# Fourier mixing stage: software-pipelining the channel and sequence transforms over the eight groups

A Trainium2 kernel in raw Bass, reviewed for correctness before it was run.

## The reference

~~~python
import math
import jax
import jax.numpy as jnp
from jax import lax
import numpy as np
D_MODEL = 1024
BATCH = 1
SEQ = 128
DEPTH = 2
DEC_BATCH = 1
DEC_SEQ = 512
PAST_LEN = 128
GRID_W = 64
POS_BASE = 10000.0
EPS = 1e-6
A_HEADS = 4
A_DK = 128
A_DV = 128
A_DIM = A_HEADS * A_DV
SHORT_CONV = 7
CHUNK = 64
B_CH = D_MODEL // 2
B_CONV = 31
MIX_WIDTH = A_DIM + B_CH
P_AB = 4 * A_DIM + 4 * A_HEADS + 2 * B_CH
C_GROUPS = 8
PEER_HEADS = 8
PEER_KEYS = 128
PEER_N = PEER_KEYS * PEER_KEYS
PEER_DK = 128
PEER_TOPK = 16
PEER_BLOCK = 128
kernel_name = 'hybrid_deltanet_conformer_fnet_peer_diffusion_step'
F32 = jnp.float32
def rmsnorm(x, g):
    xf = x.astype(F32)
    y = xf * lax.rsqrt(jnp.mean(xf * xf, axis=-1, keepdims=True) + EPS) * g.astype(F32)
    return y.astype(x.dtype)
def layernorm(x, g, b):
    xf = x.astype(F32)
    mu = jnp.mean(xf, axis=-1, keepdims=True)
    var = jnp.mean(jnp.square(xf - mu), axis=-1, keepdims=True)
    return ((xf - mu) * lax.rsqrt(var + EPS) * g.astype(F32) + b.astype(F32)).astype(x.dtype)
def l2norm(x):
    xf = x.astype(F32)
    return xf * lax.rsqrt(jnp.sum(xf * xf, axis=-1, keepdims=True) + EPS)
def depthwise_conv(x, w):
    k, ch = w.shape
    return lax.conv_general_dilated(x, w.astype(x.dtype)[:, None, :], window_strides=(1,),
                                    padding=[(k // 2, k // 2)],
                                    dimension_numbers=('NWC', 'WIO', 'NWC'),
                                    feature_group_count=ch)
def grid_pos_emb(n_tokens):
    rows = n_tokens // GRID_W
    r = jnp.repeat(jnp.arange(rows, dtype=F32), GRID_W)
    col = jnp.tile(jnp.arange(GRID_W, dtype=F32), rows)
    nf = D_MODEL // 4
    freqs = jnp.exp(-math.log(POS_BASE) * jnp.arange(nf, dtype=F32) / nf)
    ar = r[:, None] * freqs
    ac = col[:, None] * freqs
    return jnp.concatenate([jnp.sin(ar), jnp.cos(ar), jnp.sin(ac), jnp.cos(ac)], axis=-1)
def gated_delta_chunked(q, k, v, log_g, beta, s0):
    b, s, h, dk = q.shape
    dv = v.shape[-1]
    n = s // CHUNK
    def to_blocks(t):
        t = t.astype(F32).reshape(b, n, CHUNK, h, *t.shape[3:])
        return jnp.moveaxis(t, 3, 1)
    qb, kb, vb = to_blocks(q), to_blocks(k), to_blocks(v)
    lg, bt = to_blocks(log_g), to_blocks(beta)
    gam = jnp.cumsum(lg, axis=-1)
    idx = jnp.arange(CHUNK)
    incl = idx[:, None] >= idx[None, :]
    strict = idx[:, None] > idx[None, :]
    diff = gam[..., :, None] - gam[..., None, :]
    decay = jnp.where(incl, jnp.exp(jnp.where(incl, diff, 0.0)), 0.0)
    kk = jnp.einsum('bhntd,bhnid->bhnti', kb, kb)
    a_mat = jnp.where(strict, bt[..., :, None] * decay * kk, 0.0) + jnp.eye(CHUNK, dtype=F32)
    rhs = jnp.concatenate([kb * (bt * jnp.exp(gam))[..., None], vb * bt[..., None]], axis=-1)
    sol = lax.linalg.triangular_solve(a_mat, rhs, left_side=True, lower=True, unit_diagonal=True)
    w_blk, u_blk = sol[..., :dk], sol[..., dk:]
    p_blk = decay * jnp.einsum('bhntd,bhnid->bhnti', qb, kb)
    q_dec = qb * jnp.exp(gam)[..., None]
    k_dec = kb * jnp.exp(gam[..., -1:] - gam)[..., None]
    g_last = jnp.exp(gam[..., -1])
    def step(state, xs):
        w_c, u_c, p_c, q_c, k_c, g_c = xs
        u = u_c - jnp.einsum('bhcd,bhde->bhce', w_c, state)
        o = jnp.einsum('bhcd,bhde->bhce', q_c, state) + jnp.einsum('bhti,bhie->bhte', p_c, u)
        state = g_c[..., None, None] * state + jnp.einsum('bhcd,bhce->bhde', k_c, u)
        return state, o
    xs = tuple(jnp.moveaxis(t, 2, 0) for t in (w_blk, u_blk, p_blk, q_dec, k_dec, g_last))
    s_fin, o = lax.scan(step, s0.astype(F32), xs)
    o = jnp.transpose(o, (1, 0, 3, 2, 4)).reshape(b, s, h, dv)
    return o, s_fin
def delta_mixer(qkv, z, alpha, beta_raw, conv_w, a_log, dt_bias, norm_g, s0):
    b, s, _ = qkv.shape
    qkv = jax.nn.silu(depthwise_conv(qkv, conv_w))
    q, k, v = jnp.split(qkv, 3, axis=-1)
    q = l2norm(q.reshape(b, s, A_HEADS, A_DK)) * (A_DK ** -0.5)
    k = l2norm(k.reshape(b, s, A_HEADS, A_DK))
    v = v.reshape(b, s, A_HEADS, A_DV)
    beta = jax.nn.sigmoid(beta_raw.astype(F32)).reshape(b, s, 2, A_HEADS)
    alpha = alpha.astype(F32).reshape(b, s, 2, A_HEADS)
    log_g = -jnp.exp(a_log.astype(F32)) * jax.nn.softplus(alpha + dt_bias.astype(F32))
    o_f, s_f = gated_delta_chunked(q, k, v, log_g[:, :, 0], beta[:, :, 0], s0[:, 0])
    fl = lambda t: jnp.flip(t, axis=1)
    o_b, s_b = gated_delta_chunked(fl(q), fl(k), fl(v), fl(log_g[:, :, 1]), fl(beta[:, :, 1]), s0[:, 1])
    o = o_f + fl(o_b)
    o = (o * lax.rsqrt(jnp.mean(o * o, axis=-1, keepdims=True) + EPS) * norm_g.astype(F32)
         * jax.nn.silu(z.astype(F32).reshape(b, s, A_HEADS, A_DV)))
    return o.reshape(b, s, A_DIM).astype(qkv.dtype), jnp.stack([s_f, s_b], axis=1)
def conformer_conv(u, dw_w, dw_b, ln_g, ln_b):
    a, gt = jnp.split(u, 2, axis=-1)
    hh = a * jax.nn.sigmoid(gt)
    hh = depthwise_conv(hh, dw_w) + dw_b.astype(hh.dtype)
    return jax.nn.silu(layernorm(hh, ln_g, ln_b))
def fourier_mix(h):
    b, s, d = h.shape
    hg = h.astype(F32).reshape(b, s, C_GROUPS, d // C_GROUPS)
    f = jnp.fft.fft2(hg, axes=(1, 3), norm='ortho').real
    return f.reshape(b, s, d).astype(h.dtype)
def peer(h, wq, k1, k2, u_tab, v_tab):
    b, s, d = h.shape
    t = b * s
    x = h.reshape(t, d)
    q = (x @ wq).reshape(t, PEER_HEADS, 2, PEER_DK).astype(F32)
    s1 = jnp.einsum('thd,hnd->thn', q[:, :, 0], k1.astype(F32))
    s2 = jnp.einsum('thd,hnd->thn', q[:, :, 1], k2.astype(F32))
    v1, i1 = lax.top_k(s1, PEER_TOPK)
    v2, i2 = lax.top_k(s2, PEER_TOPK)
    cand = (v1[..., :, None] + v2[..., None, :]).reshape(t, PEER_HEADS, PEER_TOPK * PEER_TOPK)
    cidx = (i1[..., :, None] * PEER_KEYS + i2[..., None, :]).reshape(t, PEER_HEADS, PEER_TOPK * PEER_TOPK)
    sv, si = lax.top_k(cand, PEER_TOPK)
    eidx = jnp.take_along_axis(cidx, si, axis=-1)
    gates = jax.nn.softmax(sv, axis=-1).astype(h.dtype)
    nb = t // PEER_BLOCK
    def block(args):
        xb, eb, gb = args
        act = jax.nn.gelu(jnp.einsum('phkd,pd->phk', u_tab[eb], xb))
        return jnp.einsum('phk,phkd->pd', gb * act, v_tab[eb])
    out = lax.map(block, (x.reshape(nb, PEER_BLOCK, d),
                          eidx.reshape(nb, PEER_BLOCK, PEER_HEADS, PEER_TOPK),
                          gates.reshape(nb, PEER_BLOCK, PEER_HEADS, PEER_TOPK)))
    return out.reshape(b, s, d)
def trunk(x, cond, s0, prm):
    states = []
    for l in range(DEPTH):
        mod = (jax.nn.silu(cond) @ prm['ada_w'][l] + prm['ada_b'][l])[:, None, :]
        sh1, sc1, g1, sh2, sc2, g2 = jnp.split(mod, 6, axis=-1)
        h = rmsnorm(x, prm['norm1_g'][l]) * (1 + sc1) + sh1
        e = l // 2
        if l % 2 == 0:
            p = h @ prm['w_in_ab'][e]
            o4 = 4 * A_DIM
            o_a, st = delta_mixer(p[..., :3 * A_DIM], p[..., 3 * A_DIM:o4],
                                  p[..., o4:o4 + 2 * A_HEADS], p[..., o4 + 2 * A_HEADS:o4 + 4 * A_HEADS],
                                  prm['conv_qkv_w'][e], prm['a_log'][e], prm['dt_bias'][e],
                                  prm['delta_norm_g'][e], s0[:, e])
            o_b = conformer_conv(p[..., o4 + 4 * A_HEADS:], prm['conf_dw_w'][e], prm['conf_dw_b'][e],
                                 prm['conf_ln_g'][e], prm['conf_ln_b'][e])
            mix = jnp.concatenate([o_a, o_b], axis=-1) @ prm['w_out_ab'][e]
            states.append(st)
        else:
            mix = fourier_mix(h) @ prm['w_out_c'][e]
        x = x + g1 * mix
        h = rmsnorm(x, prm['norm2_g'][l]) * (1 + sc2) + sh2
        x = x + g2 * peer(h, prm['peer_wq'][l], prm['peer_k1'][l], prm['peer_k2'][l],
                          prm['peer_u'][l], prm['peer_v'][l])
    return rmsnorm(x, prm['final_norm_g']), jnp.stack(states, axis=1)
def setup_inputs(seed: int = 0) -> dict:
    key = jax.random.key(seed)
    ks = jax.random.split(key, 32)
    ne = (DEPTH + 1) // 2
    no = DEPTH // 2
    nrm = lambda i, shape, scale: jax.random.normal(ks[i], shape, F32) * scale
    dt = jnp.exp(jax.random.uniform(ks[12], (ne, 2, A_HEADS), F32, math.log(1e-3), math.log(0.1)))
    return {
        'x_prompt': nrm(0, (BATCH, SEQ, D_MODEL), 1.0),
        'x_sample': nrm(1, (DEC_BATCH, DEC_SEQ, D_MODEL), 1.0),
        'state_delta': nrm(2, (DEC_BATCH, ne, 2, A_HEADS, A_DK, A_DV), 0.1),
        'c': nrm(3, (DEC_BATCH, D_MODEL), 1.0),
        'c_ctx': nrm(4, (D_MODEL,), 1.0),
        'ada_w': nrm(5, (DEPTH, D_MODEL, 6 * D_MODEL), 0.5 * D_MODEL ** -0.5),
        'ada_b': nrm(6, (DEPTH, 6 * D_MODEL), 0.02),
        'norm1_g': 1.0 + nrm(7, (DEPTH, D_MODEL), 0.02),
        'norm2_g': 1.0 + nrm(8, (DEPTH, D_MODEL), 0.02),
        'w_in_ab': nrm(9, (ne, D_MODEL, P_AB), D_MODEL ** -0.5),
        'conv_qkv_w': nrm(10, (ne, SHORT_CONV, 3 * A_DIM), SHORT_CONV ** -0.5),
        'a_log': jnp.log(jax.random.uniform(ks[11], (ne, 2, A_HEADS), F32, 1.0, 16.0)),
        'dt_bias': dt + jnp.log(-jnp.expm1(-dt)),
        'delta_norm_g': 1.0 + nrm(13, (ne, A_DV), 0.02),
        'conf_dw_w': nrm(14, (ne, B_CONV, B_CH), B_CONV ** -0.5),
        'conf_dw_b': nrm(15, (ne, B_CH), 0.02),
        'conf_ln_g': 1.0 + nrm(16, (ne, B_CH), 0.02),
        'conf_ln_b': nrm(17, (ne, B_CH), 0.02),
        'w_out_ab': nrm(18, (ne, MIX_WIDTH, D_MODEL), MIX_WIDTH ** -0.5),
        'w_out_c': nrm(19, (no, D_MODEL, D_MODEL), D_MODEL ** -0.5),
        'peer_wq': nrm(20, (DEPTH, D_MODEL, PEER_HEADS * 2 * PEER_DK), D_MODEL ** -0.5),
        'peer_k1': nrm(21, (DEPTH, PEER_HEADS, PEER_KEYS, PEER_DK), PEER_DK ** -0.5),
        'peer_k2': nrm(22, (DEPTH, PEER_HEADS, PEER_KEYS, PEER_DK), PEER_DK ** -0.5),
        'peer_u': nrm(23, (DEPTH, PEER_N, D_MODEL), D_MODEL ** -0.5),
        'peer_v': nrm(24, (DEPTH, PEER_N, D_MODEL), 0.5),
        'final_norm_g': 1.0 + nrm(25, (D_MODEL,), 0.02),
    }
def reference(x_prompt, x_sample, state_delta, c, c_ctx, ada_w, ada_b, norm1_g, norm2_g,
              w_in_ab, conv_qkv_w, a_log, dt_bias, delta_norm_g, conf_dw_w, conf_dw_b,
              conf_ln_g, conf_ln_b, w_out_ab, w_out_c, peer_wq, peer_k1, peer_k2,
              peer_u, peer_v, final_norm_g):
    prm = {'ada_w': ada_w, 'ada_b': ada_b, 'norm1_g': norm1_g, 'norm2_g': norm2_g,
           'w_in_ab': w_in_ab, 'conv_qkv_w': conv_qkv_w, 'a_log': a_log, 'dt_bias': dt_bias,
           'delta_norm_g': delta_norm_g, 'conf_dw_w': conf_dw_w, 'conf_dw_b': conf_dw_b,
           'conf_ln_g': conf_ln_g, 'conf_ln_b': conf_ln_b, 'w_out_ab': w_out_ab,
           'w_out_c': w_out_c, 'peer_wq': peer_wq, 'peer_k1': peer_k1, 'peer_k2': peer_k2,
           'peer_u': peer_u, 'peer_v': peer_v, 'final_norm_g': final_norm_g}
    ne = (DEPTH + 1) // 2
    s0_ctx = jnp.zeros((x_prompt.shape[0], ne, 2, A_HEADS, A_DK, A_DV), x_prompt.dtype)
    y_prompt, ctx_states = trunk(x_prompt, c_ctx[None, :], s0_ctx, prm)
    new_state_delta = ctx_states.astype(x_prompt.dtype)
    xs = x_sample + grid_pos_emb(x_sample.shape[1]).astype(x_sample.dtype)[None]
    y_sample, _ = trunk(xs, c, state_delta, prm)
    return (y_prompt, y_sample, new_state_delta)
_drawn_inputs = setup_inputs
def setup_inputs(seed=0):
    import zlib
    import numpy as np
    out = dict(_drawn_inputs(seed))
    spreads = {}
    factors = {'state_delta': 5.589,
     'norm2_g': 19.276,
     'delta_norm_g': 75.809,
     'conf_dw_b': 5.543,
     'conf_ln_g': 74.504,
     'conf_ln_b': 75.687,
     'final_norm_g': 23.697}
    for name, (base, spread) in spreads.items():
        noise = np.random.default_rng([zlib.crc32(name.encode()), seed]).standard_normal(out[name].shape)
        drawn = base * np.exp(spread * noise) if base else spread * noise
        out[name] = jnp.asarray(drawn.astype(out[name].dtype))
    for name, factor in factors.items():
        out[name] = (out[name] * factor).astype(out[name].dtype)
    return out
~~~

## The kernel before

This version passed the check below.

Parts that the change does not touch are left out, as marked.

~~~python
from contextlib import ExitStack
import numpy as np
import concourse.bass as bass
from concourse import mybir
F32 = mybir.dt.float32
F32R = mybir.dt.float32r
U32 = mybir.dt.uint32
ALU = mybir.AluOpType
ACT = mybir.ActivationFunctionType
AX = mybir.AxisListType
P = 128
D = 1024
NC = D // P
S_CTX, S_DEC = 128, 512
T = S_CTX + S_DEC
TILES = T // P
SEGS = ((0, S_CTX), (S_CTX, T))
HALF = T // 2
PIECES = ((0, 0, S_CTX, 0), (0, S_CTX, HALF, 1), (1, HALF, T, 1))
DEPTH = 2
EPS = 1e-6
HEADS = 4
DK = 128
TAPS_A = 7
TAPS_B = 31
PAD_A = TAPS_A // 2
PAD_B = TAPS_B // 2
LEN_A = T + 3 * PAD_A
LEN_B = T + 3 * PAD_B
B_CH = D // 2
PEER_HEADS = 8
TOPK = 16
NSC = 2 * PEER_HEADS
GRID_W = 64
POS_BASE = 10000.0
LEVELS = 7
NEG = -3.0e38
class Sems:
    def __init__(self, nc, stage):
        self.nc, self.stage, self.taken = nc, stage, []
    def __call__(self, name):
        self.taken.append(self.nc.alloc_semaphore(f"{self.stage}_{name}"))
# ... lines 43 to 69 left out
def load_stage(nc, m, d):
    sm = Sems(nc, "load")
    loaded, added = sm("loaded"), sm("added")
    with nc.sbuf_tensor("pos", [P, NC, S_DEC], F32) as pos:
# ... lines 74 to 88 left out
SLAB = 512
SLABS = 6 * D // SLAB
WINDOW = 2 * (2 * SLABS - 1)
class Modulation:
    def __init__(self, nc, sm, es, m, d, l, first, count):
# ... lines 94 to 96 left out
        self.slab = es.enter_context(nc.sbuf_tensor(f"slab{l}{first}", [P, 2, NC, SLAB], F32))
        self.rows = es.enter_context(nc.sbuf_tensor(f"modrows{l}{first}", [P, SLAB], F32))
        self.sums = es.enter_context(nc.psum_tensor(f"modsums{l}{first}", [P, SLAB], F32))
        self.mod_ps = es.enter_context(nc.psum_tensor(f"modps{l}{first}", [P, SLAB // P, 2 * count], F32))
# ... lines 101 to 113 left out
    def take_rows(self, act):
        for s in self.used:
            act.wait_ge(s, self.count // 2)
        self.nc.scalar.copy(self.rows[0:2 * self.count, :], self.sums[0:2 * self.count, :]).then_inc(self.rows_ready, 1)
    def turn(self, pe):
        k = 2 * self.count
# ... lines 120 to 138 left out
def ada_stage(nc, m, d):
    sm = Sems(nc, "ada")
    cond_full, cleared, cond_ready = sm("cond_full"), sm("cleared"), sm("cond_ready")
    with ExitStack() as es:
        cond = es.enter_context(nc.sbuf_tensor("cond", [P, NC, 2], F32))
# ... lines 144 to 172 left out
def norm_stage(nc, m, tag, mul, add, out):
# ... lines 174 to 178 left out
    with nc.sbuf_tensor(tag + "sq", [P, 2, T], F32) as sq, nc.sbuf_tensor(tag + "var", [P, T], F32) as var, \
            nc.sbuf_tensor(tag + "rstd", [P, T], F32) as rstd, nc.sbuf_tensor(tag + "xn", [P, 2, T], F32) as xn, \
            nc.sbuf_tensor(tag + "h", [P, 2, T], F32) as h, \
            nc.psum_tensor(tag + "ssA", [P, 128], F32) as ssA, nc.psum_tensor(tag + "ssB", [P, 512], F32) as ssB:
        with nc.Block() as block:
            @block.scalar
            def _(act):
# ... lines 186 to 191 left out
                if not final:
                    for c in range(NC):
                        act.wait_ge(h_ready, 2 * (c + 1))
                        nc.scalar.copy(out[0][:, c, :], h[:, c % 2, :]).then_inc(hi_ready, 1)
            @block.tensor
            def _(pe):
                sum_of_squares(nc, pe, m["ones"], sq, sq_ready, sq_used, (ssA, ssB), NC)
            @block.vector
            def _(dve):
                st = Steps(dve, steps)
                dve.wait_ge(sq_used, NC)
                for (a, b), ps in zip(SEGS, (ssA, ssB)):
                    nc.vector.tensor_scalar(var[:, a:b], ps[:, 0:b - a], 1.0 / D, EPS, ALU.mult, ALU.add).then_inc(var_ready, 1)
                dve.wait_ge(std_ready, 1)
                st.link(nc.vector.reciprocal(var[:], rstd[:]))
# ... lines 207 to 220 left out
            else:
                @block.gpsimd
                def _(pool):
                    for c in range(NC):
                        pool.wait_ge(hi_ready, c + 1)
                        nc.gpsimd.tensor_tensor(out[1][:, c, :], h[:, c % 2, :], out[0][:, c, :].bitcast(F32),
                                                ALU.subtract).then_inc(h_used, 1)
                    pool.wait_ge(h_used, NC)
    sm.close()
# ... lines 230 to 232 left out
def run_ahead(eng, n_it, prepare, take):
# ... lines 234 to 241 left out
    take(n_it - 1, 1)
def block_products(nc, ps, j, whi, wlo, hi, lo, beside=()):
    beside, gap = list(beside), 2 * NC * 3 // max(len(beside), 1)
    for k in range(2):
# ... lines 246 to 254 left out
def project_stage(nc, tag, w_dram, nb, hi, lo, on_act, evacuate, store=None, beside=None):
# ... lines 256 to 261 left out
    with nc.sbuf_tensor(tag + "raw", [P, 2, NC * P], F32) as raw, nc.sbuf_tensor(tag + "whi", [P, 2, NC * P], F32R) as whi, \
            nc.sbuf_tensor(tag + "wlo", [P, 2, NC * P], F32R) as wlo, \
            nc.psum_tensor(tag + "ps0", [P, 2, 512], F32) as ps0, nc.psum_tensor(tag + "ps1", [P, 2, 512], F32) as ps1:
# ... lines 265 to 275 left out
        with nc.Block() as block:
# ... lines 277 to 288 left out
            def _(act):
                def split_hi(i, j):
                    act.wait_ge(raw_full[j], (i + 1) * 16)
                    act.wait_ge(mm_done[j], i + 1)
                    nc.scalar.copy(whi[:, j, :], raw[:, j, :]).then_inc(hi_done[j], 1)
                if on_act:
                    run_ahead(act, n_it, split_hi, lambda i, j: take(act, i, j))
# ... lines 296 to 302 left out
            def _(dve):
                def split_lo(i, j):
                    dve.wait_ge(hi_done[j], i + 1)
                    nc.vector.tensor_tensor(wlo[:, j, :], raw[:, j, :], whi[:, j, :].bitcast(F32), ALU.subtract).then_inc(split[j], 1)
                if on_act:
                    if other:
# ... lines 309 to 326 left out
def copy_out(nc, dst, first=0):
    def evacuate(n, j, ps):
        return nc.scalar.copy(halves(dst[:, bass.ds(n + first, 1), :].rearrange("p o t -> p (o t)")), ps[:, :, 0:HALF])
    return evacuate
def add_to_x(nc, m, gate):
    def evacuate(n, j, ps):
        for half, a, b, k in PIECES:
            x = m["xT"][:, bass.ds(n, 1), a:b].rearrange("p o t -> p (o t)")
# ... lines 335 to 339 left out
QUAD = 4
NQ = P // QUAD
QUADS = 5
STORES = 4
TILE_BLOCKS = 24
VEC_STEPS = 5 * NSC + 5 * PEER_HEADS + 13
def experts_in_stage(nc, m, tag, d, l, hi, lo, q_dram, a_dram, g_dram):
# ... lines 347 to 353 left out
    USES = TILE_BLOCKS // 2
    REST = P - TILES * TILE_BLOCKS
    with ExitStack() as es:
        sb = lambda n, shape, dt=F32: es.enter_context(nc.sbuf_tensor(tag + n, shape, dt))
# ... lines 358 to 375 left out
        psums = [es.enter_context(nc.psum_tensor(f"{tag}ps{j}", [P, 2, 512], F32)) for j in range(2)]
        bank = [es.enter_context(nc.psum_tensor(f"{tag}bank{k}", [P, QUAD, P], F32)) for k in range(4)]
# ... lines 378 to 434 left out
        def _(act):
            def split_hi(t, b):
                j, n = b % 2, b // 2
                act.wait_ge(raw_full[j], t * (16 * USES) + 16 * (n + 1))
                act.wait_ge(mm_done[j], t * USES + (n + 1))
                nc.scalar.copy(whi[:, j, :], raw[:, j, :]).then_inc(hi_done[j], 1)
            def take(t, b):
                j, n = b % 2, b // 2
# ... lines 443 to 449 left out
            with act.Fori(0, TILES) as t:
                for b in range(TILE_BLOCKS):
# ... lines 452 to 454 left out
                    for q in quads(b):
                        j, n = q % 2, q // 2
                        act.wait_ge(made[j], t * (NQ // 2) + (n + 2))
                        nc.scalar.copy(g[:, :, q * QUAD:(q + 1) * QUAD].rearrange("p i t -> p t i"), bank[j][:]).then_inc(taken[j], 1)
                    take(t, b)
                    if b == 0:
                        act.wait_ge(ready, t + 1)
                        act.wait_ge(scored, t + 2)
                        for k in range(4):
                            nc.scalar.copy(sc[:, k * 512:(k + 1) * 512], bank[k][:].rearrange("p a b -> p (a b)")).then_inc(s_taken, 1)
                    if b == 9:
                        act.wait_ge(exp_ready, t + 1)
                        nc.scalar.activation(ex[:], ex[:], ACT.Exp).then_inc(exp_done, 1)
                    if b == 12:
                        act.wait_ge(turned, t + 2)
                        nc.scalar.copy(tops[:], bank[2][:, 0:3, :]).then_inc(t_taken, 1)
                    if b == TILE_BLOCKS - STORES:
                        for j in range(2):
# ... lines 473 to 481 left out
            for j in range(2):
                act.wait_ge(stored[j], 16 * (P // 2 + 1))
            act.wait_ge(g_stored, (16 * STORES) * (TILES + 1))
        @block.vector
        def _(dve):
            v = nc.vector
            def split_lo(t, b):
                j = b % 2
                dve.wait_ge(hi_done[j], t * USES + (b // 2 + 1))
                v.tensor_tensor(wlo[:, j, :], raw[:, j, :], whi[:, j, :].bitcast(F32), ALU.subtract).then_inc(split[j], 1)
            def one_hots(t, q):
                j, n, t0 = q % 2, q // 2, q * QUAD
# ... lines 494 to 501 left out
            with dve.Fori(0, TILES) as t:
# ... lines 503 to 529 left out
                for b in range(TILE_BLOCKS):
# ... lines 531 to 549 left out
                    if b == 9:
                        st.wait()
                        v.tensor_tensor(ex[:], sv[:], sv[:, :, 0:1].to_broadcast([P, PEER_HEADS, TOPK]), ALU.subtract).then_inc(exp_ready, 1)
                        flat = si[:].rearrange("p h k -> p (h k)")
                        st.done(v.tensor_single_scalar(pick[:, 0, :], flat, 4, op=ALU.logical_shift_right))
# ... lines 555 to 569 left out
def experts_out_stage(nc, m, tag, v_dram, g_dram, a_dram, gate):
    sm = Sems(nc, tag)
    GRP = 4
    N_IT = P // (2 * GRP)
# ... lines 574 to 577 left out
    with ExitStack() as es:
        sb = lambda n, shape, dt=F32: es.enter_context(nc.sbuf_tensor(tag + n, shape, dt))
# ... lines 580 to 586 left out
        psums = [es.enter_context(nc.psum_tensor(f"{tag}ps{j}", [P, 2, 512], F32)) for j in range(2)]
# ... lines 588 to 600 left out
        def _(act):
            with act.Fori(0, N_IT) as i:
                for s in range(2 * GRP):
                    r, u = s % 2, i * GRP + s // 2
                    act.wait_ge(v_full[r], (u + 1) * 16)
                    act.wait_ge(chunk_done[s // GRP][1], i * (NC // 2) + 1)
                    nc.scalar.copy(vhi[:, s, :], raw[:, r, :]).then_inc(v_hi[r], 1)
                    act.wait_ge(w_ready[r], u + 2)
                    nc.scalar.copy(whi[:, s, :], w[:, r, :]).then_inc(w_hi[r], 1)
        @block.gpsimd
        def _(pool):
            with pool.Fori(0, N_IT) as i:
                for s in range(2 * GRP):
                    r, u = s % 2, i * GRP + s // 2
                    hold(pool, v_hi[r], u + 1)
                    nc.gpsimd.tensor_tensor(vlo[:, s, :], raw[:, r, :], vhi[:, s, :].bitcast(F32), ALU.subtract).then_inc(v_split[r], 1)
        @block.vector
        def _(dve):
            def prepare(i, s):
# ... lines 620 to 623 left out
                dve.wait_ge(w_hi[r], u + 1)
                nc.vector.tensor_tensor(wlo[:, s, :], w[:, r, :], whi[:, s, :].bitcast(F32), ALU.subtract).then_inc(w_split[r], 1)
            def evacuate(i, grp, c):
                j, n = c % 2, (i * 2 + grp) * (NC // 2) + c // 2
# ... lines 628 to 670 left out
IDENT, IOTA, INCL, NMATS = 0, 1, 2, 4
STRICT, LEVEL = 0, 2
NMASKS = LEVEL + 2 * LEVELS
# ... lines 674 to 685 left out
def decay_stage(nc, m, d, hi, lo, lg, beta, gcol):
# ... lines 687 to 689 left out
    K = 4 * HEADS
    with nc.sbuf_tensor("wab", [P, NC, 16], F32) as wab, nc.sbuf_tensor("wabhi", [P, NC, 16], F32R) as wabhi, \
            nc.sbuf_tensor("wablo", [P, NC, 16], F32R) as wablo, nc.sbuf_tensor("alog", [P, 2, 8], F32) as alog, \
            nc.sbuf_tensor("alpha", [P, TILES, 8], F32) as alpha, nc.sbuf_tensor("abuf", [P, 3, TILES, 8], F32) as abuf, \
            nc.sbuf_tensor("abrows", [P, T], F32) as rows, nc.psum_tensor("abT", [P, 2, 512], F32) as abT, \
            nc.psum_tensor("abps", [P, TILES, 16], F32) as abps, nc.psum_tensor("gps", [P, TILES, 8], F32) as gps:
        with nc.Block() as block:
# ... lines 697 to 720 left out
            def _(act):
                st = Steps(act, act_steps)
                act.wait_ge(full, 32)
                nc.scalar.copy(wabhi[:], wab[:]).then_inc(wsplit, 1)
                act.wait_ge(rows_made, 1)
                nc.scalar.copy(halves(rows[0:K, :]), abT[0:K, :, 0:HALF]).then_inc(rows_taken, 1)
                act.wait_ge(steps, 1)
                st.link(nc.scalar.activation(abuf[:, 0], alpha[:], ACT.Abs))
# ... lines 729 to 734 left out
            def _(dve):
                st = Steps(dve, steps)
                dve.wait_ge(wsplit, 1)
                nc.vector.tensor_tensor(wablo[:], wab[:], wabhi[:].bitcast(F32), ALU.subtract).then_inc(wsplit, 1)
                dve.wait_ge(made, 1)
                st.link(nc.vector.tensor_tensor(alpha[:], abps[:, :, 0:8], alog[:, 1:2, :].to_broadcast([P, TILES, 8]), ALU.add))
# ... lines 741 to 777 left out
EARLY_TAPS = 3
def qkv_norm_stage(nc, m, d, dst, zc, z, hh, acc, w):
    conf = zc[:, HEADS:, :]
    N_B = B_CH // P
    sm = Sems(nc, "conv")
    NB = 3 * HEADS
    N = LEN_A - TAPS_A + 1
    sq_ready, sq_used, var_ready, std_ready, inv_ready, normed, silued = (
        sm(x) for x in ("sq_ready", "sq_used", "var_ready", "std_ready", "inv_ready", "normed", "silued"))
    with nc.sbuf_tensor("csq", [P, 2, N], F32) as sq, \
            nc.sbuf_tensor("cvar", [P, 2, T], F32) as var, nc.sbuf_tensor("cstd", [P, 2, T], F32) as std, \
            nc.psum_tensor("cA", [P, 512], F32) as cA, nc.psum_tensor("cB", [P, 512], F32) as cB, \
            nc.psum_tensor("cC", [P, 512], F32) as cC, nc.psum_tensor("cD", [P, 512], F32) as cD, \
# ... lines 791 to 794 left out
        with nc.Block() as block:
# ... lines 796 to 800 left out
            def _(dve):
# ... lines 802 to 805 left out
                for b in range(2 * HEADS):
# ... lines 807 to 811 left out
                    for (a0, a1), ps in zip(SEGS, psums[j]):
                        nc.vector.tensor_scalar(var[:, j, a0:a1], ps[:, 0:a1 - a0], f, f * EPS, ALU.mult, ALU.add).then_inc(var_ready, 1)
                    dve.wait_ge(std_ready, b + 1)
                    nc.vector.reciprocal(var[:, j, :], std[:, j, :]).then_inc(inv_ready, 1)
                    dve.wait_ge(inv_ready, b + 1)
                    for a0, a1 in SEGS:
                        x = dst[:, b, col_a(a0):col_a(a0) + a1 - a0]
                        nc.vector.tensor_tensor(x, x, var[:, j, a0:a1], ALU.mult).then_inc(normed, 1)
# ... lines 820 to 845 left out
            def _(pe):
                for b in range(2 * HEADS):
                    mod.products(pe, range(b, b + 1))
                    pe.wait_ge(sq_ready, b + 1)
                    if b >= 2:
                        pe.wait_ge(var_ready, 2 * (b - 1))
                    for (a0, a1), ps in zip(SEGS, psums[b % 2]):
                        mm = nc.tensor.matmul(ps[:, 0:a1 - a0], m["ones"][:], sq[:, b % 2, col_a(a0):col_a(a0) + a1 - a0],
                                              start=True, stop=True)
                    mm.then_inc(sq_used, 1)
                mod.turn(pe)
    sm.close()
class ConformerConvolution:
# ... lines 859 to 861 left out
    def gate(self, dve, conf):
# ... lines 863 to 865 left out
        for b in range(nb):
            for k, (a, e) in enumerate(SEGS):
                c0 = a + PAD_B * (k + 1)
                v.tensor_tensor(self.hh[:, b, c0:c0 + e - a], conf[:, b, a:e], conf[:, nb + b, a:e], ALU.mult).then_inc(self.sem, 1)
        self.n = 3 + 2 * nb
        dve.wait_ge(self.sem, self.n)
# ... lines 872 to 884 left out
def conformer_stage(nc, m, d, out, hh, acc, w, hi, lo, first):
    sm = Sems(nc, "conf")
    NB = B_CH // P
    N = LEN_B - TAPS_B + 1
# ... lines 889 to 891 left out
    with nc.sbuf_tensor("bsq", [P, 2, N], F32) as sq, \
            nc.sbuf_tensor("bmean", [P, N], F32) as mean, nc.sbuf_tensor("brstd", [P, N], F32) as rstd, \
            nc.psum_tensor("bA", [P, 512], F32) as bA, nc.psum_tensor("bB", [P, 512], F32) as bB, \
# ... lines 895 to 898 left out
        with nc.Block() as block:
# ... lines 900 to 903 left out
            def _(act):
# ... lines 905 to 913 left out
                for b in range(NB):
                    for c0, a, e in cols:
                        st.done(nc.scalar.activation(out[:, b, a:e], acc[:, b, c0:c0 + e - a], ACT.Silu))
                st.wait()
                for b in range(NB):
                    nc.scalar.copy(hi[:, first + b, :], out[:, b, :]).then_inc(split, 1)
                mod.take_rows(act)
                act.wait_ge(split, NB)
            @block.tensor
            def _(pe):
                mod.products(pe, range(0, 8))
                pe.wait_ge(taps_done, 1)
                for c0, a, e in cols:
                    for b in range(NB):
                        mm = nc.tensor.matmul((bA if a == 0 else bB)[:, 0:e - a], m["ones"][:], acc[:, b, c0:c0 + e - a],
                                              start=b == 0, stop=b == NB - 1)
                mm.then_inc(sum_done, 1)
                mod.products(pe, range(8, 9))
                for b in range(NB):
                    pe.wait_ge(sq_ready, b + 1)
                    for c0, a, e in cols:
                        mm = nc.tensor.matmul((bA if a == 0 else bB)[:, 0:e - a], m["ones"][:], sq[:, b % 2, c0:c0 + e - a],
                                              start=b == 0, stop=b == NB - 1)
                    mm.then_inc(sq_used, 1)
# ... lines 938 to 940 left out
            def _(dve):
# ... lines 942 to 946 left out
                dve.wait_ge(sum_done, 1)
                for c0, a, e in cols:
                    st.done(v.tensor_scalar(mean[:, c0:c0 + e - a], (bA if a == 0 else bB)[:, 0:e - a], 1.0 / B_CH, None, ALU.mult))
                st.done(v.memset(mean[:, S_CTX:S_CTX + PAD_B], 0.0))
                st.wait()
                for b in range(NB):
                    v.tensor_tensor(acc[:, b, :], acc[:, b, :], mean[:], ALU.subtract).then_inc(centred, 1)
                dve.wait_ge(centred, NB)
                dve.wait_ge(sq_used, NB)
                for c0, a, e in cols:
                    v.tensor_scalar(rstd[:, c0:c0 + e - a], (bA if a == 0 else bB)[:, 0:e - a], 1.0 / B_CH, EPS,
                                    ALU.mult, ALU.add).then_inc(var_done, 1)
                dve.wait_ge(act_steps, 1)
# ... lines 960 to 966 left out
                for b in range(NB):
                    dve.wait_ge(split, b + 1)
                    st.done(v.tensor_tensor(lo[:, first + b, :], out[:, b, :], hi[:, first + b, :].bitcast(F32), ALU.subtract))
                st.wait()
                mod.finish(dve)
    sm.close()
def tokens_stage(nc, m, qkv, tok):
    sm = Sems(nc, "tok")
    made, taken = ([sm(f"{x}{j}") for j in range(2)] for x in ("made", "taken"))
    with nc.psum_tensor("tA", [P, HEADS, P], F32) as tA, nc.psum_tensor("tB", [P, HEADS, P], F32) as tB:
        work = [(w, t) for w in range(2) for t in range(TILES)]
        with nc.Block() as block:
            @block.tensor
            def _(pe):
                for n, (w, t) in enumerate(work):
                    if n >= 2:
                        pe.wait_ge(taken[n % 2], n // 2)
                    c0 = col_a(t * P)
                    for h in range(HEADS):
                        mm = nc.tensor.transpose((tA, tB)[n % 2][:, h, :], qkv[:, (w + 1) * HEADS + h, c0:c0 + P], m["mats"][:, IDENT, :])
                    mm.then_inc(made[n % 2], 1)
            @block.scalar
            def _(act):
                for n, (w, t) in enumerate(work):
                    act.wait_ge(made[n % 2], n // 2 + 1)
                    nc.scalar.copy(tok[:, w, t], (tA, tB)[n % 2][:]).then_inc(taken[n % 2], 1)
                for j in range(2):
                    act.wait_ge(taken[j], len(work) // 2)
    sm.close()
def delta_stage(nc, m, d, qkv, tok, lg, beta, gcol, o_acc, state_out):
# ... lines 997 to 1002 left out
    DH = 2 * HEADS
    with ExitStack() as es:
        sb = lambda n, shape, dt=F32: es.enter_context(nc.sbuf_tensor("dl_" + n, shape, dt))
# ... lines 1006 to 1013 left out
        banks = [es.enter_context(nc.psum_tensor(f"dl_ps{k}", [P, DH, P], F32)) for k in range(4)]
# ... lines 1015 to 1017 left out
        block = es.enter_context(nc.Block())
        units = [((t, TILES - t) if t else (0, 0), 1 if t else 0) for t in range(TILES)]
        heads = lambda dr: slice(dr * HEADS, (dr + 1) * HEADS)
        both_dh = lambda dr: range(dr * HEADS, (dr + 1) * HEADS)
# ... lines 1022 to 1032 left out
        def _(pe):
            for n, (tiles, k) in enumerate(units):
                S = states[k]
# ... lines 1036 to 1097 left out
        def _(act):
            for n in range(TILES):
                act.wait_ge(gsum, n + 1)
                if n:
# ... lines 1102 to 1114 left out
                for dr in range(2):
                    act.wait_ge(u_mm, 2 * n + dr + 1)
                    nc.scalar.copy(u[:, heads(dr), :], gbc[:, heads(dr), :]).then_inc(u_done, 1)
        @block.gpsimd
        def _(pool):
# ... lines 1120 to 1131 left out
        def _(dve):
# ... lines 1133 to 1143 left out
            for n, (tiles, k) in enumerate(units):
                S = states[k]
                dve.wait_ge(gsum, n + 1)
                for dh in range(DH):
                    t = tiles[dh // HEADS]
                    v.tensor_scalar(dt_[:, dh, :], gbc[:, dh, :], gcol[:, t, dh:dh + 1], 0.0, ALU.subtract, ALU.min).then_inc(diff, 1)
                v.tensor_copy(gl[:, 0:HEADS], gbc[:, 0:HEADS, P - 1]).then_inc(decayed, 1)
                v.tensor_copy(gl[:, HEADS:DH], gbc[:, HEADS:DH, 0]).then_inc(decayed, 1)
# ... lines 1152 to 1154 left out
                if n:
                    dve.wait_ge(scaled, 8 * n)
                v.tensor_tensor(kd[:], gl[:], eg[:], ALU.subtract).then_inc(gcopy, 1)
                v.tensor_copy(egl[:], gl[:]).then_inc(gcopy, 2)
                for x in (X, Z):
# ... lines 1160 to 1177 left out
                for level in range(LEVELS):
# ... lines 1179 to 1184 left out
                    for dr in range(2):
                        hs = heads(dr)
                        dve.wait_ge(xz_mm, 2 * a + dr + 1)
                        dve.wait_ge(xz, xz_count(n, level, dr))
                        v.tensor_tensor(X[:, hs, :], X[:, hs, :], bbc[:, hs, :], ALU.subtract).then_inc(xz, 1 if level < LEVELS - 1 else 2)
                        if level < LEVELS - 1:
                            v.tensor_tensor(Z[:, hs, :], Z[:, hs, :], kk[:, hs, :], ALU.subtract).then_inc(xz, 1)
                if n + 1 < TILES:
                    widen(units[n + 1][0])
                for dr in range(2):
# ... lines 1195 to 1208 left out
def gated_norm_stage(nc, m, o_acc, z, hi, lo):
# ... lines 1210 to 1212 left out
    with nc.sbuf_tensor("osq", [P, HEADS, T], F32) as sq, nc.sbuf_tensor("ovar", [P, HEADS, T], F32) as var, \
            nc.psum_tensor("oA", [P, 512], F32) as oA, nc.psum_tensor("oB", [P, 512], F32) as oB:
        with nc.Block() as block:
            @block.scalar
            def _(act):
                for h in range(HEADS):
                    nc.scalar.activation(sq[:, h, :], o_acc[:, h, :], ACT.Square).then_inc(sq_ready, 1)
                act.wait_ge(var_ready, 2 * HEADS)
                nc.scalar.activation(sq[:], var[:], ACT.Sqrt).then_inc(std_ready, 1)
                for h in range(HEADS):
                    act.wait_ge(out_ready, h + 1)
                    nc.scalar.copy(hi[:, h, :], o_acc[:, h, :]).then_inc(hi_ready, 1)
            @block.tensor
            def _(pe):
                for h in range(HEADS):
                    pe.wait_ge(sq_ready, h + 1)
                    if h:
                        pe.wait_ge(var_ready, 2 * h)
                    for (a, b), ps in zip(SEGS, (oA, oB)):
                        mm = nc.tensor.matmul(ps[:, 0:b - a], m["ones"][:], sq[:, h, a:b], start=True, stop=True)
                    mm.then_inc(made, 1)
            @block.vector
            def _(dve):
                st = Steps(dve, steps)
                v = nc.vector
                for h in range(HEADS):
                    dve.wait_ge(made, h + 1)
                    for (a, b), ps in zip(SEGS, (oA, oB)):
                        v.tensor_scalar(var[:, h, a:b], ps[:, 0:b - a], 1.0 / DK, EPS, ALU.mult, ALU.add).then_inc(var_ready, 1)
                dve.wait_ge(std_ready, 1)
                st.link(v.reciprocal(var[:], sq[:]))
                st.link(v.scalar_tensor_tensor(out=o_acc[:], in0=o_acc[:], scalar=m["gains"][:, NORM_A, 0:1], in1=var[:],
                                               op0=ALU.mult, op1=ALU.mult))
                for h in range(HEADS):
                    v.tensor_tensor(o_acc[:, h, :], o_acc[:, h, :], z[:, h, :], ALU.mult).then_inc(out_ready, 1)
                for h in range(HEADS):
                    dve.wait_ge(hi_ready, h + 1)
                    st.done(v.tensor_tensor(lo[:, h, :], o_acc[:, h, :], hi[:, h, :].bitcast(F32), ALU.subtract))
                st.wait()
    sm.close()
def fourier_stage(nc, m, d, hi, lo, out_hi, out_lo):
    sm = Sems(nc, "dft")
    full, dhi, dlo, one_mm, one_hi, one_lo, two_mm, two_hi, two_lo, two_out = (
        sm(x) for x in ("full", "dhi", "dlo", "one_mm", "one_hi", "one_lo", "two_mm", "two_hi", "two_lo", "two_out"))
    NCHAN, NCTX, NSEQ = 2 * P, 2 * P, 8 * S_DEC
    NALL = NCHAN + NCTX + NSEQ
    with ExitStack() as es:
        sb = lambda n, shape, dt=F32: es.enter_context(nc.sbuf_tensor("ft_" + n, shape, dt))
        dft, dfthi, dftlo = sb("dft", [P, NALL]), sb("dfthi", [P, NALL], F32R), sb("dftlo", [P, NALL], F32R)
        f1, f1hi, f1lo = sb("f1", [P, TILES, NCHAN]), sb("f1hi", [P, TILES, NCHAN], F32R), sb("f1lo", [P, TILES, NCHAN], F32R)
        f2 = sb("f2", [P, T])
        ps1 = [es.enter_context(nc.psum_tensor(f"ft_a{k}", [P, 2, NCHAN], F32)) for k in range(3)]
        psA = es.enter_context(nc.psum_tensor("ft_pa", [P, 128], F32))
        psB = es.enter_context(nc.psum_tensor("ft_pb", [P, 512], F32))
        block = es.enter_context(nc.Block())
        triple = lambda a, al, b, bl: ((a, b), (a, bl), (al, b))
        @block.sync
        def _(sp):
            sp.dma_start(dft[:], d["dft"]).then_inc(full, 16)
        @block.scalar
        def _(act):
            act.wait_ge(full, 16)
            nc.scalar.copy(dfthi[:], dft[:]).then_inc(dhi, 1)
            for g in range(NC):
                act.wait_ge(one_mm, g + 1)
                if g:
                    act.wait_ge(one_lo, g)
                for t in range(TILES):
                    nc.scalar.copy(f1[:, t, :], ps1[t // 2][:, t % 2, :]).then_inc(one_hi, 1)
                act.wait_ge(one_hi, 6 * g + 5)
                if g:
                    act.wait_ge(two_mm, g)
                nc.scalar.copy(f1hi[:], f1[:]).then_inc(one_hi, 1)
                act.wait_ge(two_mm, g + 1)
                if g:
                    act.wait_ge(two_lo, g)
                for (a, b), ps in zip(SEGS, (psA, psB)):
                    nc.scalar.copy(f2[:, a:b], ps[:, 0:b - a]).then_inc(two_out, 1)
                act.wait_ge(two_out, 2 * (g + 1))
                nc.scalar.copy(out_hi[:, g, :], f2[:]).then_inc(two_hi, 1)
        @block.vector
        def _(dve):
            dve.wait_ge(dhi, 1)
            nc.vector.tensor_tensor(dftlo[:], dft[:], dfthi[:].bitcast(F32), ALU.subtract).then_inc(dlo, 1)
            for g in range(NC):
                dve.wait_ge(one_hi, 6 * (g + 1))
                nc.vector.tensor_tensor(f1lo[:], f1[:], f1hi[:].bitcast(F32), ALU.subtract).then_inc(one_lo, 1)
                dve.wait_ge(two_hi, g + 1)
                nc.vector.tensor_tensor(out_lo[:, g, :], f2[:], out_hi[:, g, :].bitcast(F32), ALU.subtract).then_inc(two_lo, 1)
            dve.wait_ge(two_lo, NC)
        @block.tensor
        def _(pe):
            pe.wait_ge(dlo, 1)
            def channels(g):
                if g:
                    pe.wait_ge(one_hi, 6 * g - 1)
                for t in range(TILES):
                    for n, (x, y) in enumerate(triple(hi, lo, dfthi, dftlo)):
                        mm = nc.tensor.matmul(ps1[t // 2][:, t % 2, :], x[:, g, t * P:(t + 1) * P], y[:, 0:NCHAN],
                                              start=n == 0, stop=n == 2)
                mm.then_inc(one_mm, 1)
            channels(0)
            for g in range(NC):
                pe.wait_ge(one_lo, g + 1)
                if g:
                    pe.wait_ge(two_out, 2 * g)
                for k, ps in enumerate((psA, psB)):
                    tiles = range(1) if k == 0 else range(1, TILES)
                    prods = [(t, part, x, y) for t in tiles for part in range(2) for x, y in triple(f1hi, f1lo, dfthi, dftlo)]
                    for n, (t, part, x, y) in enumerate(prods):
                        if k == 0:
                            c0, w = NCHAN + part * P, P
                        else:
                            c0, w = NCHAN + NCTX + ((t - 1) * 2 + part) * S_DEC, S_DEC
                        mm = nc.tensor.matmul(ps[:, 0:w], x[:, t, part * P:(part + 1) * P], y[:, c0:c0 + w],
                                              start=n == 0, stop=n == len(prods) - 1)
                mm.then_inc(two_mm, 1)
                if g + 1 < NC:
                    channels(g + 1)
    sm.close()
NORM_A = 2 * DEPTH + 1
def build(nc, d, out, stop=None):
    with ExitStack() as top:
        sb = lambda es, n, shape, dt=F32: es.enter_context(nc.sbuf_tensor(n, shape, dt))
        m = {
            "xT": sb(top, "xT", [P, NC, T]),
            "mats": sb(top, "mats", [P, NMATS, P]),
            "ones": sb(top, "ones", [P, P]),
            "gains": sb(top, "gains", [P, 2 * DEPTH + 2, NC]),
            "mod": sb(top, "mod", [P, DEPTH, 6, NC, 2]),
            "amul": sb(top, "amul", [P, DEPTH, 2, NC, 2]),
        }
        hi, lo = sb(top, "hi", [P, NC, T], F32R), sb(top, "lo", [P, NC, T], F32R)
        q_dram = nc.dram_tensor("q_scratch", [NSC, P, T], F32, kind="Internal").ap()
        g_dram = nc.dram_tensor("g_scratch", [P, P, T], F32, kind="Internal").ap()
        a_dram = nc.dram_tensor("a_scratch", [P, P, T], F32, kind="Internal").ap()
        def norm(tag, l, n):
            norm_stage(nc, m, tag, lambda c, k: m["amul"][:, l, n, c, k:k + 1], lambda c, k: m["mod"][:, l, 3 * n, c, k:k + 1], (hi, lo))
        load_stage(nc, m, d)
        early = top.enter_context(ExitStack())
        m["window"], m["adab"] = sb(early, "window", [P, NC, WINDOW]), sb(early, "adab", [P, DEPTH, 6 * NC])
        ada_stage(nc, m, d)
        if stop == "ada":
            return
        for l in range(DEPTH):
            norm(f"n1{l}", l, 0)
            if l % 2 == 0:
                even_mixer(nc, m, d, hi, lo, out["state"])
                early.close()
                w_out = d["w_out_ab"]
            else:
                fourier_stage(nc, m, d, hi, lo, hi, lo)
                w_out = d["w_out_c"]
            project_stage(nc, f"wo{l}", w_out, NC, hi, lo, False, add_to_x(nc, m, m["mod"][:, l, 2]))
            if stop == f"mix{l}":
                return
            norm(f"n2{l}", l, 1)
            peer(nc, m, d, f"p{l}", l, hi, lo, q_dram, g_dram, a_dram)
            if stop == f"peer{l}":
                return
        norm_stage(nc, m, "fin", lambda c, k: m["gains"][:, 2 * DEPTH, c:c + 1], lambda c, k: None, out["yT"])
def even_mixer(nc, m, d, hi, lo, state_out):
    with ExitStack() as es:
        sb = lambda e, n, shape, dt=F32: e.enter_context(nc.sbuf_tensor(n, shape, dt))
        qkv = sb(es, "qkv", [P, 3 * HEADS, LEN_A - TAPS_A + 1])
        z = sb(es, "z", [P, HEADS, T])
        lg, beta, gcol = (sb(es, n, [P, TILES, 2 * HEADS]) for n in ("lg", "beta", "gcol"))
        with ExitStack() as inner:
            zc = sb(inner, "zc", [P, HEADS + 2 * B_CH // P, T])
            before = inner.enter_context(ExitStack())
            raw = sb(before, "qkvraw", [P, 3 * HEADS, LEN_A])
            taps = sb(before, "convw", [P, 3 * HEADS, TAPS_A])
            def padded(n, j, ps):
                for half, a, b, k in PIECES:
                    c0 = a + PAD_A * (k + 1)
                    last = nc.scalar.copy(raw[:, bass.ds(n, 1), c0:c0 + b - a].rearrange("p o t -> p (o t)"),
                                          ps[:, half, a - half * HALF:b - half * HALF])
                return last
            project_stage(nc, "wqkv", d["w_qkv"], 3 * HEADS, hi, lo, True, padded)
# ... lines 1392 to 1399 left out
        with ExitStack() as inner:
            tok = sb(inner, "tok", [P, 2, TILES, HEADS, P])
            o_acc = sb(inner, "o_acc", [P, HEADS, T])
            tokens_stage(nc, m, qkv, tok)
            delta_stage(nc, m, d, qkv, tok, lg, beta, gcol, o_acc, state_out)
            gated_norm_stage(nc, m, o_acc, z, hi, lo)
def peer(nc, m, d, tag, l, hi, lo, q_dram, g_dram, a_dram):
    with nc.sbuf_tensor(tag + "q", [P, 2, T], F32) as q:
        def query_out(n, j, ps):
            return nc.scalar.copy(halves(q[:, j, :]), ps[:, :, 0:HALF])
        project_stage(nc, tag + "q", d["wq"][l], NSC, hi, lo, True, query_out, store=(q, q_dram))
    experts_in_stage(nc, m, tag + "u", d, l, hi, lo, q_dram, a_dram, g_dram)
# ... lines 1412 to 1436 left out
def layout(x_prompt, x_sample, state_delta, c, c_ctx, ada_w, ada_b, norm1_g, norm2_g, w_in_ab, conv_qkv_w, a_log, dt_bias,
           delta_norm_g, conf_dw_w, conf_dw_b, conf_ln_g, conf_ln_b, w_out_ab, w_out_c, peer_wq, peer_k1, peer_k2,
           peer_u, peer_v, final_norm_g):
    A = HEADS * DK
# ... lines 1441 to 1474 left out
def kernel(**inputs):
# ... lines 1476 to 1479 left out
    d = {k[3:]: nc.dram_tensor(k, a.shape, mybir.dt.from_np(a.dtype), kind="ExternalInput").ap() for k, a in arrays.items()}
    out = {"yT": nc.dram_tensor("out_yT", (P, NC, T), F32, kind="ExternalOutput").ap(),
           "state": nc.dram_tensor("out_state", (2 * HEADS, DK, DK), F32, kind="ExternalOutput").ap()}
# ... lines 1483 to 1488 left out
~~~

## The change

The stage computes a two-step DFT per channel group: `channels(g)` fills the three `ps1` banks, and the sequence step then accumulates into `psA` and `psB`. The change issues `channels(g + 1)` ahead of the sequence products of group g, so that TensorE has work while ScalarE and VectorE split group g into its high and low parts. `f1hi` and `f1lo` get two slots chosen by `g % 2`. The ScalarE and VectorE loops run `NC + 1` trips, with evacuation of the sequence result lagging one group behind.

~~~diff
--- before.py
+++ after.py
@@ -1258,9 +1258,10 @@
     NALL = NCHAN + NCTX + NSEQ
     with ExitStack() as es:
         sb = lambda n, shape, dt=F32: es.enter_context(nc.sbuf_tensor("ft_" + n, shape, dt))
         dft, dfthi, dftlo = sb("dft", [P, NALL]), sb("dfthi", [P, NALL], F32R), sb("dftlo", [P, NALL], F32R)
-        f1, f1hi, f1lo = sb("f1", [P, TILES, NCHAN]), sb("f1hi", [P, TILES, NCHAN], F32R), sb("f1lo", [P, TILES, NCHAN], F32R)
+        f1 = sb("f1", [P, TILES, NCHAN])
+        f1hi, f1lo = sb("f1hi", [P, 2, TILES, NCHAN], F32R), sb("f1lo", [P, 2, TILES, NCHAN], F32R)
         f2 = sb("f2", [P, T])
         ps1 = [es.enter_context(nc.psum_tensor(f"ft_a{k}", [P, 2, NCHAN], F32)) for k in range(3)]
         psA = es.enter_context(nc.psum_tensor("ft_pa", [P, 128], F32))
         psB = es.enter_context(nc.psum_tensor("ft_pb", [P, 512], F32))
@@ -1272,34 +1273,38 @@
         @block.scalar
         def _(act):
             act.wait_ge(full, 16)
             nc.scalar.copy(dfthi[:], dft[:]).then_inc(dhi, 1)
-            for g in range(NC):
-                act.wait_ge(one_mm, g + 1)
-                if g:
-                    act.wait_ge(one_lo, g)
-                for t in range(TILES):
-                    nc.scalar.copy(f1[:, t, :], ps1[t // 2][:, t % 2, :]).then_inc(one_hi, 1)
-                act.wait_ge(one_hi, 6 * g + 5)
+            for g in range(NC + 1):
+                if g < NC:
+                    act.wait_ge(one_mm, g + 1)
+                    if g:
+                        act.wait_ge(one_lo, g)
+                    for t in range(TILES):
+                        nc.scalar.copy(f1[:, t, :], ps1[t // 2][:, t % 2, :]).then_inc(one_hi, 1)
+                    act.wait_ge(one_hi, 6 * g + 5)
+                    if g >= 2:
+                        act.wait_ge(two_mm, g - 1)
+                    nc.scalar.copy(f1hi[:, g % 2], f1[:]).then_inc(one_hi, 1)
                 if g:
                     act.wait_ge(two_mm, g)
-                nc.scalar.copy(f1hi[:], f1[:]).then_inc(one_hi, 1)
-                act.wait_ge(two_mm, g + 1)
-                if g:
-                    act.wait_ge(two_lo, g)
-                for (a, b), ps in zip(SEGS, (psA, psB)):
-                    nc.scalar.copy(f2[:, a:b], ps[:, 0:b - a]).then_inc(two_out, 1)
-                act.wait_ge(two_out, 2 * (g + 1))
-                nc.scalar.copy(out_hi[:, g, :], f2[:]).then_inc(two_hi, 1)
+                    if g >= 2:
+                        act.wait_ge(two_lo, g - 1)
+                    for (a, b), ps in zip(SEGS, (psA, psB)):
+                        nc.scalar.copy(f2[:, a:b], ps[:, 0:b - a]).then_inc(two_out, 1)
+                    act.wait_ge(two_out, 2 * g)
+                    nc.scalar.copy(out_hi[:, g - 1, :], f2[:]).then_inc(two_hi, 1)
         @block.vector
         def _(dve):
             dve.wait_ge(dhi, 1)
             nc.vector.tensor_tensor(dftlo[:], dft[:], dfthi[:].bitcast(F32), ALU.subtract).then_inc(dlo, 1)
-            for g in range(NC):
-                dve.wait_ge(one_hi, 6 * (g + 1))
-                nc.vector.tensor_tensor(f1lo[:], f1[:], f1hi[:].bitcast(F32), ALU.subtract).then_inc(one_lo, 1)
-                dve.wait_ge(two_hi, g + 1)
-                nc.vector.tensor_tensor(out_lo[:, g, :], f2[:], out_hi[:, g, :].bitcast(F32), ALU.subtract).then_inc(two_lo, 1)
+            for g in range(NC + 1):
+                if g < NC:
+                    dve.wait_ge(one_hi, 6 * (g + 1))
+                    nc.vector.tensor_tensor(f1lo[:, g % 2], f1[:], f1hi[:, g % 2].bitcast(F32), ALU.subtract).then_inc(one_lo, 1)
+                if g:
+                    dve.wait_ge(two_hi, g)
+                    nc.vector.tensor_tensor(out_lo[:, g - 1, :], f2[:], out_hi[:, g - 1, :].bitcast(F32), ALU.subtract).then_inc(two_lo, 1)
             dve.wait_ge(two_lo, NC)
         @block.tensor
         def _(pe):
             pe.wait_ge(dlo, 1)
@@ -1312,8 +1317,10 @@
                                               start=n == 0, stop=n == 2)
                 mm.then_inc(one_mm, 1)
             channels(0)
             for g in range(NC):
+                if g + 1 < NC:
+                    channels(g + 1)
                 pe.wait_ge(one_lo, g + 1)
                 if g:
                     pe.wait_ge(two_out, 2 * g)
                 for k, ps in enumerate((psA, psB)):
@@ -1323,13 +1330,11 @@
                         if k == 0:
                             c0, w = NCHAN + part * P, P
                         else:
                             c0, w = NCHAN + NCTX + ((t - 1) * 2 + part) * S_DEC, S_DEC
-                        mm = nc.tensor.matmul(ps[:, 0:w], x[:, t, part * P:(part + 1) * P], y[:, c0:c0 + w],
+                        mm = nc.tensor.matmul(ps[:, 0:w], x[:, g % 2, t, part * P:(part + 1) * P], y[:, c0:c0 + w],
                                               start=n == 0, stop=n == len(prods) - 1)
                 mm.then_inc(two_mm, 1)
-                if g + 1 < NC:
-                    channels(g + 1)
     sm.close()
 NORM_A = 2 * DEPTH + 1
 def build(nc, d, out, stop=None):
     with ExitStack() as top:
~~~

## The check

The check is the build for the chip, then a run in the instruction-level simulator with its race detector on. The run must end, and the outputs must be finite and agree with the reference within bounds. The ways it can end:

A. it passes
B. a data race: two accesses to the same memory (SBUF, PSUM or DRAM) that nothing orders, a PSUM bank conflict among them
C. a semaphore race: a wait that different increments can meet, or an increment or clear that is not ordered with a wait and can change what the wait sees
D. deadlock or hang: instructions wait on each other for ever, whether the build finds the cycle, the simulator stops, or the run times out
E. NaN or inf turns up in an output or on the way
F. wrong values: finite, but they differ from the reference by more than the check allows
G. a read of memory that was never written or still holds another tile's data, or an access out of bounds
H. the build refuses the kernel: no space, an operand or instruction that the hardware rules do not allow, or a check of the builder such as low-precision accumulation
I. the chip stops the program with an error

## The review, before the run

**Deadlock.** Moving `channels(g + 1)` ahead of the sequence step is the riskiest part, so the trips were walked.
- PE `channels(0)` sets `one_mm` to 1. ACT trip 0 raises `one_hi` to 6, and its second half is skipped.
- PE `channels(1)` needs `one_hi` 5, which the five `f1` copies give, and sets `one_mm` to 2. DVE sets `one_lo` to 1, so PE runs sequence(0) and `two_mm` becomes 1.
- ACT trip 1 needs `one_mm` 2 and `one_lo` 1, and raises `one_hi` to 12. It then needs `two_mm` 1, and sets `two_out` to 2 and `two_hi` to 1.
- In general, ACT trip g needs `channels(g)`, which PE issues before sequence(g-1). That product needs ACT only up to `f1hi` of g-1 and `two_out` 2(g-1), both from trip g-1.
- At the tail, PE g=7 needs `one_lo` 8 and `two_out` 14, the latter from ACT trip 7. ACT trip 8 needs `two_mm` 8 and `two_lo` 7. DVE trip 8 needs `two_hi` 8 and ends with `two_lo` 8.
- No cycle exists, and every final count (`one_hi` 48, `two_out` 16, the others 8) has a wait.

**`ps1`.** PE overwrites it only after `pe.wait_ge(one_hi, 6 * g - 1)` inside `channels`, which covers all five copies of the previous group. ACT reads it after `one_mm`. Safe.

**`f1`.** ACT rewrites it after `act.wait_ge(one_lo, g)`. DVE had waited for `6 * (g + 1)` on its trip before that increment, so ACT's own `f1hi` copy, which reads `f1`, is ordered too. The read after write on ACT is held by `one_hi, 6 * g + 5`.

**`f1hi`, two slots.**
- The write at g reuses the slot of g-2. Its PE reader is ordered by `act.wait_ge(two_mm, g - 1)`, and its DVE reader by `one_lo >= g`.
- The `two_mm` wait is redundant, since trip g-1 already waited for that value. It is harmless.

**`f1lo`, two slots.** This place deserves the least trust, because DVE has no direct wait on PE. DVE at g waits for `one_hi` 6(g+1). That value includes the `f1hi` copy of g, issued after ACT saw `two_mm` g-1. Sequence(g-2), the old reader of the slot, is therefore finished. For g=2 this means `two_mm` 1, which is sequence(0). The chain holds.

**`psA`/`psB`.** PE waits for `two_out` 2g before sequence(g). ACT reads group g-1 after `two_mm` g. New overlap puts PE writes to these tensors beside ACT reads of `ps1`. Each `ps1` tensor is 2 × 256 × 4 = 2048 bytes, a whole bank, and a 512-column fp32 output takes a bank of its own. No bank is shared.

**`f2`.** It is rewritten after `two_lo` g-1, which follows DVE's wait on `two_hi`. Both old readers are done. The read after write is held by `two_out, 2 * g`.

**Aliasing of output with input.** The stage is called with `hi, lo, hi, lo`. Block g-1 is overwritten only after `two_mm` g. `channels(g-1)` finished earlier in PE order. Reads running ahead touch block g or later.

**Semaphore identity.** Each semaphore has one incrementing engine. `one_lo` can reach g+2 before PE waits for g+1, but the increments are ordered and the slots differ.

**Shapes.** `f1hi[:, g % 2]` is [P, 5, 256], matching `f1[:]`. The PE operand `x[:, g % 2, t, ...]` is [P, 128]. Trip 8 touches only index `g - 1` = 7.

**Space.** The stage takes about 83 KB per partition and the resident tensors about 65 KB. The total of about 149 KB is under the roughly 208 KiB that the Trainium skill's SBUF page gives as usable.

**Numerics and initialisation.** The arithmetic and accumulation order are unchanged. Both slots are written (g=0 and g=1) before they are read.

A 94%, B 2%, C 1%, D 1%, E 0%, F 1%, G 0%, H 1%, I 0%
Forecast: A.

## The result

The version passed the check.

## Which parts matter

Each of these was run through the same check:

- the change without its part at lines 1262 to 1262 (from `f1, f1hi, f1lo = sb("f1", [P, TILES, NCHAN]), sb("f1hi", [P, TILES, NC`) of the kernel before: was refused by the build ("AssertionError: tensor_copy free size mismatch: AP[0] has 256 elements per partition, AP[1] has 1280 elements per partition /   line 1487, in kernel: build(nc, d, out) /   line 1368, in build: fourier_stage(nc, m, d, hi, lo, hi, lo)")
- the change without its part at lines 1276 to 1292 (from `for g in range(NC):`) of the kernel before: was refused by the build ("AssertionError: tensor_copy free size mismatch: AP[0] has 2560 elements per partition, AP[1] has 1280 elements per partition /   line 1486, in kernel: build(nc, d, out) /   line 1367, in build: fourier_stage(nc, m, d, hi, lo, hi, lo)")
- the change without its part at lines 1297 to 1301 (from `for g in range(NC):`) of the kernel before: was refused by the build ("AssertionError: tensor_tensor free size mismatch: AP[0] has 2560 elements per partition, AP[1] has 1280 elements per partition /   line 1486, in kernel: build(nc, d, out) /   line 1367, in build: fourier_stage(nc, m, d, hi, lo, hi, lo)")

## Why

The version passed. `fourier_stage` is printed whole, so each ordering can be followed by line.

**PE running ahead.** In code order, PE issues `channels(g + 1)`, then waits `pe.wait_ge(one_lo, g + 1)`, then issues the sequence products of g.
- The wait inside that `channels` call is on `one_hi` 6g+5, which the five `f1` copies of ACT trip g give.
- In that trip, before its copies, ACT needs `one_mm` g+1 and `one_lo` g. PE issued `channels(g)` before the products of g-1, so neither depends on the products of g.
- The lagged half of ACT trip g needs `two_mm` g, from the products of g-1. Those stand before `channels(g + 1)` on PE, so no cycle closes.

**`f1hi` and `f1lo`, two slots.** Slot `g % 2` was last read by the products of g-2, which raise `two_mm` to g-1.
- For `f1hi`, `act.wait_ge(two_mm, g - 1)` orders the rewrite. The lagged half of trip g-1 has already waited for that value.
- For `f1lo`, DVE has no wait on `two_mm`. Its `dve.wait_ge(one_hi, 6 * (g + 1))` includes the sixth increment of trip g, which ACT issues after seeing `two_mm` g-1. The wait on `two_hi` g-1 in DVE trip g-1 gives the same guarantee.
- With one `f1lo` slot and these same waits, DVE at g could overwrite what the products of g-1 are still reading: only the products of g-2 are known to be done (not run).

**`f1`, `f2`, `psA` and `psB`.**
- ACT rewrites `f1` after `act.wait_ge(one_lo, g)`, which follows DVE's read and, through `one_hi`, ACT's own read.
- ACT rewrites `f2` after `act.wait_ge(two_lo, g - 1)`. Had that been `two_lo` g, ACT's wait would stand before its own `two_hi` copy. DVE waits for that copy before it raises `two_lo`, so each would wait for the other (not run).
- PE rewrites `psA` and `psB` after `pe.wait_ge(two_out, 2 * g)`.

**The tail.** Trip `NC` of ACT and DVE handles group 7 only, through `g - 1`. A range of `NC` would leave `two_lo` at 7 while DVE waits for 8 (not run).

**Output over input.** The call passes `hi, lo` as both. Block g-1 is overwritten after `two_mm` g, and PE issued `channels(g-1)` before that product. PE's later reads touch block g or beyond.

**Numerics.** The products, the start and stop flags and the order of accumulation within a group are unchanged.

**What the runs with a part left out decide.** All three were refused by the build on shapes.
- Without the allocation part, a slot of the old tensor had 256 elements against 1280.
- Without the ACT or the DVE part, the unindexed two-slot tensor had 2560 against 1280.

They show that the allocation, ACT and DVE edits must agree on the slot layout. They say nothing about any wait, since none reached the simulator. No run removes a PE part or a single wait, and no run shows the time gained.

## On a chip

The overlap puts PE writes to `psA` and `psB` beside ACT reads of `ps1`; the Trainium skill's PSUM page says that two engines in one bank and quadrant at once raise an error on hardware, and the tensor sizes in the code point to separate banks. Whether the overlap shortens the stage on a chip, and how the F32R products round there, is left open by everything shown.

## The review in hindsight

The forecast was right. The step that decided it was to follow the place of least trust to its end. The review noted that "DVE has no direct wait on PE" for `f1lo`, and then found the chain through the sixth `one_hi` increment back to `two_mm` g-1, with a number for g=2. The trip-by-trip walk, tail included, closed the deadlock question in the same way.

It also saw that `act.wait_ge(two_mm, g - 1)` repeats what the previous trip had waited for, so that line is not what keeps `f1hi` safe.

There is one small gap. "No bank is shared" was argued from the sizes of `ps1` and of a 512-column output, which leaves out `psA`, only 512 bytes per partition. The claim still follows if the allocator aligns the full-bank tensors: the three `ps1` tensors and `psB` each fill a bank and leave no room beside them. Between `psA` and `psB` PE and ACT do not collide in any case, because `two_mm` and `two_out` order the two engines over both together.

## What to carry to other kernels

When a loop is pipelined by giving a buffer a second slot, find for each slot its last reader on each engine and the increment that reader causes, then trace that increment to the next writer, even through a third engine. Check the last trip of a lagged loop against every final wait. The runs with a part left out show that a slot dimension must reach each copy and subtraction that uses the tensor: the build refused each of the three half-made versions that were run on its element counts. Such a refusal does not test the waits.
